# A change to a kernel

A Trainium2 kernel in Tile. Each change is traced through the code before it is run; then its result is given, and at the end why.

## The inputs

From the reference program:

~~~python
D_MODEL = 1024
BATCH = 1
SEQ = 512
DEPTH = 1
HEAD_DIM = 64
BLOCK = 128
N_META = 16
META_PAD = BLOCK - N_META
WINDOW = 128
ROPE_THETA = 10000.0
RMS_EPS = 1e-6
NEG_INF = -1e30
SWA_Q_HEADS = 16
SWA_KV_HEADS = 4
SWA_GROUP = SWA_Q_HEADS // SWA_KV_HEADS
SWA_WIDTH = SWA_Q_HEADS * HEAD_DIM
DIFF_HEADS = 8
DIFF_V_DIM = 2 * HEAD_DIM
DIFF_WIDTH = DIFF_HEADS * DIFF_V_DIM
D_FF = ((8 * D_MODEL // 3 + 255) // 256) * 256
QA_COLS = SWA_Q_HEADS * HEAD_DIM
KA_COLS = SWA_KV_HEADS * HEAD_DIM
VA_COLS = SWA_KV_HEADS * HEAD_DIM
QB_COLS = DIFF_HEADS * 2 * HEAD_DIM
KB_COLS = DIFF_HEADS * 2 * HEAD_DIM
VB_COLS = DIFF_WIDTH
GATE_COLS = 2 * D_MODEL
IN_COLS = QA_COLS + KA_COLS + VA_COLS + QB_COLS + KB_COLS + VB_COLS + GATE_COLS
kernel_name = "hybrid_swa_sink_diffattn_gated_encoder"
_drawn_inputs = setup_inputs
def setup_inputs(seed: int = 0) -> dict:
    key = jax.random.key(seed)
    ks = jax.random.split(key, 20)
    f32 = jnp.float32
    def nrm(k, shape, scale):
        return jax.random.normal(k, shape, f32) * scale
    def gain(k, shape):
        return 1.0 + 0.02 * jax.random.normal(k, shape, f32)
    return {
        "x": nrm(ks[0], (BATCH, SEQ, D_MODEL), 1.0),
        "meta_tokens": nrm(ks[1], (N_META, D_MODEL), 1.0),
        "pre_mix_gain": gain(ks[2], (DEPTH, D_MODEL)),
        "w_in": nrm(ks[3], (DEPTH, D_MODEL, IN_COLS), D_MODEL ** -0.5),
        "b_gate": nrm(ks[4], (DEPTH, GATE_COLS), 0.1),
        "attn_sink": nrm(ks[5], (DEPTH, SWA_Q_HEADS), 0.5),
        "lambda_q1": nrm(ks[6], (DEPTH, HEAD_DIM), 0.1),
        "lambda_k1": nrm(ks[7], (DEPTH, HEAD_DIM), 0.1),
        "lambda_q2": nrm(ks[8], (DEPTH, HEAD_DIM), 0.1),
        "lambda_k2": nrm(ks[9], (DEPTH, HEAD_DIM), 0.1),
        "diff_subln_gain": gain(ks[10], (DEPTH, DIFF_V_DIM)),
        "w_branch_swa": nrm(ks[11], (DEPTH, SWA_WIDTH, D_MODEL), SWA_WIDTH ** -0.5),
        "w_branch_diff": nrm(ks[12], (DEPTH, DIFF_WIDTH, D_MODEL), DIFF_WIDTH ** -0.5),
        "w_out": nrm(ks[13], (DEPTH, D_MODEL, D_MODEL), D_MODEL ** -0.5),
        "post_mix_gain": gain(ks[14], (DEPTH, D_MODEL)),
        "pre_ffn_gain": gain(ks[15], (DEPTH, D_MODEL)),
        "w_ffn_in": nrm(ks[16], (DEPTH, D_MODEL, 2 * D_FF), D_MODEL ** -0.5),
        "w_ffn_out": nrm(ks[17], (DEPTH, D_FF, D_MODEL), D_FF ** -0.5),
        "post_ffn_gain": gain(ks[18], (DEPTH, D_MODEL)),
    }
def setup_inputs(seed=0):
    import zlib
    import numpy as np
    out = dict(_drawn_inputs(seed))
    spreads = {}
    factors = {'attn_sink': 62.024,
     'lambda_k2': 8.0,
     'diff_subln_gain': 2.922,
     'post_mix_gain': 3.476,
     'pre_ffn_gain': 3.403,
     'post_ffn_gain': 17.949,
     'lambda_q1': 3.443}
    for name, (base, spread) in spreads.items():
        noise = np.random.default_rng([zlib.crc32(name.encode()), seed]).standard_normal(out[name].shape)
        drawn = base * np.exp(spread * noise) if base else spread * noise
        out[name] = __import__('jax').numpy.asarray(drawn.astype(out[name].dtype))
    for name, factor in factors.items():
        out[name] = (out[name] * factor).astype(out[name].dtype)
    return out
~~~

## The kernel

This version passes the check below. Parts that the changes do not touch are left out, as marked.

~~~python
from contextlib import ExitStack
import numpy as np
import concourse.bass as bass
import concourse.tile as tile
from concourse import mybir
F32 = mybir.dt.float32
F32R = mybir.dt.float32r
BF16 = mybir.dt.bfloat16
AF = mybir.ActivationFunctionType
ALU = mybir.AluOpType
AX = mybir.AxisListType
PSUM = bass.MemoryType.PSUM
P = 128
D = 1024
KT = D // P
NTOK = 512
NMETA = 16
EXT = NTOK + NMETA
HALF = EXT // 2
KX = EXT + NMETA
DFF = 2816
NFF = DFF // P
LAMBDA_INIT = 0.8 - 0.6 * 1.0
EPS = 1e-6
class Order:
    def __init__(self):
        self.t = 0.0
        self.flags = {}
        self.pend = []
    def flag(self, name):
        self.flags[name] = self.t
    def after(self, *names, lat=0.0):
        f = self.flags
        return lambda: max([f[n] for n in names], default=0.0) + lat if all(n in f for n in names) else None
    def later(self, delay, cost, fn):
        self.pend.append((self.t + delay, cost, fn))
# ... lines 37 to 74 left out
    def __init__(self, tag=None, mk=None):
        self.tag, self.mk, self.tile, self.slot = tag, mk, None, None
        self.users, self.writers, self.left = [], [], 0
    @property
    def t(self):
        if self.tile is None:
            self.tile = self.mk()
        return self.tile
class Task:
    def __init__(self, n, eng, cost, fn, prio, port, land):
        self.n, self.eng, self.cost, self.fn, self.prio, self.port, self.land = n, eng, cost, fn, prio, port, land
        self.deps, self.alloc, self.bufs, self.done, self.start = set(), [], [], None, None
class Plan:
    SLACK = {-1: 0.0, 0: 0.0, 1: 0.4, 2: 1.5, 3: 2.0, 4: 3.0, 5: 6.0, 6: 8.0, 7: 15.0}
    AFTER = dict(PE=0.22, ACT=0.07, DVE=0.07, POOL=0.12, SP=0.1)
    def __init__(self, tags):
        self.slots = {t: [0.0] * n for t, n in tags.items()}
        self.tasks, self.sigs, self.bufs, self.last = [], {}, [], {}
    def buf(self, tag=None, mk=None):
        b = Buf(tag, mk)
        self.bufs.append(b)
        return b
    def held(self, tag, tile):
        b = self.buf(tag)
        b.tile = tile
        b.slot = self.slots[tag].index(0.0)
        self.slots[tag][b.slot] = None
        return b
    def ready(self, b, t):
        k = Task(-1, "SP", 0.0, None, 0, False, 0.0)
        k.start = k.done = t
        b.writers.append(k)
# ... lines 107 to 133 left out
    def run(self):
# ... lines 135 to 138 left out
        while any(todo.values()):
            best = None
            for e, ks in todo.items():
# ... lines 142 to 168 left out
                if best is None or t < best[0]:
                    best = (t, k)
            assert best is not None, "tasks wait for each other: %s" % [
                (k.n, k.eng, k.fn.__qualname__, [b.tag for b in k.alloc]) for ks in todo.values() for k in ks
                if all(d.done is not None for d in k.deps)]
# ... lines 174 to 192 left out
def encoder(ctx, tc, I, out, dbg=None):
# ... lines 194 to 196 left out
    def dump(name, ap):
        if name in dbg:
            sp.dma_start(out=dbg[name], in_=ap)
    const = ctx.enter_context(tc.tile_pool(name="const", bufs=1))
    wp = ctx.enter_context(tc.tile_pool(name="wp", bufs=3))
    big = ctx.enter_context(tc.tile_pool(name="big", bufs=1))
    def sub_hi(lo, src, hi, eng=None):
        (eng or dve).tensor_tensor(out=lo, in0=src, in1=hi.bitcast(F32), op=ALU.subtract)
    def split(hi, lo, src, scale=None, eng=None):
        if scale is None:
            act.copy(out=hi, in_=src)
            sub_hi(lo, src, hi, eng)
        else:
            act.activation(out=hi, in_=src, func=AF.Copy, scale=scale)
            dve.scalar_tensor_tensor(out=lo, in0=src, scalar=scale, in1=hi.bitcast(F32),
                                     op0=ALU.mult, op1=ALU.subtract)
    nw = [0]
    def load_w(src, k=KT, dst=None):
        raw = wp.tile([P, k, D // k], F32, tag="wr", name="wr", bufs=RB)
        sp.dma_start(out=raw, in_=src.rearrange("p (k c) -> p k c", k=k))
        if dst is None:
            dst = [wp.tile([P, k, D // k], F32R, tag=t, name=t) for t in ("wh", "wl")]
        wh, wl = dst
# ... lines 220 to 226 left out
    def mm_t(n):
        return max(0.109, n / 2400.0 + 0.0135)
    def mm3(ps, a, b, first, last, **more):
        ah, al = a
        bh, bl = b
        pe.matmul(out=ps, lhsT=ah, rhs=bh, start=first, stop=False, **more)
        pe.matmul(out=ps, lhsT=ah, rhs=bl, start=False, stop=False, **more)
        pe.matmul(out=ps, lhsT=al, rhs=bh, start=False, stop=last, **more)
    def proj_g(ps, w, x, c0, c1):
        for k in range(KT):
            mm3(ps, (w[0][:, k, :], w[1][:, k, :]), (x[0][:, k, c0:c1], x[1][:, k, c0:c1]),
                k == 0, k == KT - 1)
            yield 3 * mm_t(c1 - c0), 0.0
    def proj(*a):
        for _ in proj_g(*a):
            pass
    def rsqrt_cols(pl, ss, n, scale, tag, extra=None, bufs=1):
        m = ss.shape[1]
        v, h, y, z = (pl.tile([P, m], F32, tag=tag + c, name=tag + c, bufs=bufs) for c in "vhyz")
        if extra is None:
            dve.tensor_scalar(out=v[:n], in0=ss, scalar1=scale, scalar2=EPS, op0=ALU.mult, op1=ALU.add)
        else:
            dve.scalar_tensor_tensor(out=v[:n], in0=ss, scalar=scale, in1=extra, op0=ALU.mult, op1=ALU.add)
        pool.tensor_tensor(out=y[:n], in0=v[:n], in1=mhalf[:n, 0:m], op=ALU.pow)
        dve.tensor_scalar(out=h[:n], in0=v[:n], scalar1=-0.5, scalar2=1.0, op0=ALU.mult, op1=ALU.mult)
        if m == 1:
            dve.scalar_tensor_tensor(out=z[:n], in0=y[:n], scalar=h[:n], in1=y[:n], op0=ALU.mult, op1=ALU.mult)
        else:
            dve.tensor_tensor(out=z[:n], in0=y[:n], in1=y[:n], op=ALU.mult)
            dve.tensor_tensor(out=z[:n], in0=z[:n], in1=h[:n], op=ALU.mult)
        dve.scalar_tensor_tensor(out=y[:n], in0=z[:n], scalar=1.5, in1=y[:n], op0=ALU.add, op1=ALU.mult)
        return y
    ident = const.tile([P, P], F32, name="ident")
    ones = const.tile([P, P], F32R, name="ones")
    vec = const.tile([P, 8 + 16 + 16 + 3], F32, name="vec")
    hb = const.tile([P, 16], F32, name="hb")
    nsink = const.tile([P, 16], F32, name="nsink")
    g08 = const.tile([P, 1], F32, name="g08")
    nlam = const.tile([P, 1], F32, name="nlam")
    qsc = const.tile([P, 1], F32, name="qsc")
    mhalf = const.tile([P, 8], F32, name="mhalf")
    epsc = const.tile([P, 1], F32, name="epsc")
    mgain = vec[:, 0:8]
    low, sign = vec[:, 41:42], vec[:, 42:43]
    zero = const.tile([P, 256], F32, name="zero")
    NB = 8
    LAT = dict(norm=8.32)
    RB = 3
    RT = 5
# ... lines 276 to 278 left out
    zp = ctx.enter_context(tc.tile_pool(name="zp", bufs=1))
    at = tc.tile_pool(name="at", bufs=1)
    atp = at.__enter__()
    rot = atp.tile([P, 3, EXT], F32, name="rot")
    rbc = atp.tile([P, EXT], F32, name="rbc")
    ps = ctx.enter_context(tc.tile_pool(name="ps", bufs=1, space=PSUM))
    swap = tc.tile_pool(name="sa", bufs=2, space=PSUM)
    sap = swap.__enter__()
    sd = []
    def s_one():
        return sap.tile([P, 512], F32, tag="Sw", name="Sw")
    def s_two(name):
        if not sd:
            swap.__exit__(None, None, None)
            sd.append(tc.tile_pool(name="sd", bufs=1, space=PSUM))
            sd.append(sd[0].__enter__())
        return sd[1].tile([P, 2, 512], F32, tag="S", name=name)
    def pr_t(n=512):
        t = ps.tile([P, 512], F32, tag="pr", name="pr", bufs=3)
        return t[:, 0:n]
    def tr_t():
        return ps.tile([P, 512], F32, tag="tr", name="tr", bufs=2)
    start = tc.manual_schedule(engines={mybir.EngineType.DVE, mybir.EngineType.Activation, mybir.EngineType.SP})
    start.__enter__()
    warm = atp.tile([P, P], BF16, tag="rt", name="warm", bufs=RT)
    dve.memset(warm, 0.0)
    wps = ps.tile([P, 512], F32, tag="av", name="wps")
    for _ in range(60):
        pe.matmul(out=wps[:, 0:P], lhsT=warm, rhs=warm, start=True, stop=True)
    xh = big.tile([P, KT, EXT], F32R, tag="xh", name="xh")
    xl = big.tile([P, KT, EXT], F32R, tag="xl", name="xl")
    X = (xh, xl)
    xn = big.tile([P, 4, D], F32, tag="t1", name="xn")
    xm = big.tile([NMETA, D], F32, tag="oh", name="xm")
    sp.dma_start(out=vec, in_=I["vec"])
    xr = [zp.tile([P, 2, EXT], F32, tag="kk", name="xr", bufs=4) for _ in range(4)]
    def x_load(k):
        sp.dma_start(out=xr[k // 2][:, k % 2], in_=I["xT"][k])
    def x_split(k):
        r = xr[k // 2][:, k % 2]
        act.activation(out=xh[:, k, :], in_=r, func=AF.Copy, scale=mgain[:, k:k + 1])
        dve.scalar_tensor_tensor(out=xl[:, k, :], in0=r, scalar=mgain[:, k:k + 1],
                                 in1=xh[:, k, :].bitcast(F32), op0=ALU.mult, op1=ALU.subtract)
    def w_half(w, n, h):
        if h == 0:
            w.extend([wp.tile([P, KT, P], F32, tag="wr", name="wr", bufs=RB),
                      wp.tile([P, KT, P], F32R, tag="wh", name="wh"), wp.tile([P, KT, P], F32R, tag="wl", name="wl")])
        ks = slice(h * KT // 2, (h + 1) * KT // 2)
        sp.dma_start(out=w[0][:, ks], in_=I["w_in"][n].rearrange("p (k c) -> p k c", k=KT)[:, ks])
        split(w[1][:, ks], w[2][:, ks], w[0][:, ks])
# ... lines 329 to 340 left out
    wV = load_w(I["w_in"][2], dst=[atp.tile([P, KT, P], F32R, tag="p", name="wV", bufs=2) for _ in range(2)])
# ... lines 342 to 352 left out
    onesf = atp.tile([P, P], F32, tag="rt", name="onesf", bufs=RT)
# ... lines 354 to 367 left out
    ss = const.tile([P, 5], F32, name="ss")
    pool.memset(ss, 1.0)
    for t in range(5):
        src, n = (xn[:, t], P) if t < 4 else (xm, NMETA)
        jk = atp.tile([P, D], BF16, tag="rt", name="jk", bufs=RT)
# ... lines 373 to 377 left out
    kraw = [atp.tile([P, EXT], F32, tag="q", name="kraw", bufs=8) for _ in range(2)]
# ... lines 379 to 383 left out
    rps = ps.tile([P, 512], F32, tag="av", name="rps")
    for t in range(4):
        rb = atp.tile([P, P], F32, tag="rt", name="rb", bufs=RT)
        dve.tensor_copy(out=rb, in_=rst[:, t:t + 1].broadcast_to([P, P]))
        pe.transpose(out=rps[:, t * P:(t + 1) * P], in_=rb, identity=ident)
    rb = atp.tile([P, P], F32, tag="rt", name="rb", bufs=RT)
# ... lines 390 to 396 left out
    lt = atp.tile([P, 4, 64], F32, tag="rt", name="lt", bufs=RT)
    sp.dma_start(out=lt, in_=I["lam"])
    lj = atp.tile([P, 2, 64], F32, tag="rt", name="lj", bufs=RT)
    ls = const.tile([P, 2], F32, name="ls")
# ... lines 401 to 406 left out
    bd1 = atp.tile([P, 512], F32R, tag="rt", name="bdm", bufs=RT)
    for c in range(2):
        pool.tensor_copy(out=bd1[:, c * 256:(c + 1) * 256], in_=zero)
    mk1 = atp.tile([P, 416], F32, tag="rt", name="mk1", bufs=RT)
    mk2 = atp.tile([P, 400], F32, tag="rt", name="mk2", bufs=RT)
# ... lines 412 to 417 left out
    def sb(tag, shape, dt, name, n, pool_=None):
        return buf(tag, lambda: (pool_ or atp).tile(shape, dt, tag=tag, name=name, bufs=n))
    def bank(tag, n, name):
        return buf(tag, lambda: ps.tile([P, 512], F32, tag=tag, name=name, bufs=n))
    nfill = [0]
    def weights(src, dep=()):
        nfill[0] += 1
        pr_ = 50 + nfill[0]
        wr = sb("wr", [P, KT, P], F32, "wr", RB, wp)
        wh, wl = (sb(t, [P, KT, P], F32R, t, 3, wp) for t in ("wh", "wl"))
# ... lines 428 to 435 left out
    def products(w, x, xb, c0, c1, dep=()):
        wh, wl = w
        pb = bank("pr", 3, "pr")
        for k in range(KT):
            T("PE", 3 * mm_t(c1 - c0),
              lambda k=k: mm3(pb.t[:, 0:c1 - c0], (wh.t[:, k, :], wl.t[:, k, :]),
                              (x[0][:, k, c0:c1], x[1][:, k, c0:c1]), k == 0, k == KT - 1),
              r=[wh, wl] + xb, w=[pb], dep=dep, prio=20 + nfill[0])
        return pb
    def rope_t(hl, pa, pb, c0, n, p0, o0, scale, more=False):
        ta = sb("ta", [P, 2, HALF], F32, "ta", 2)
        tb = sb("tb", [P, 2, HALF], F32, "tb", 1)
        m = 2 * n / 528.0
        def half(t, src, i):
            dve.tensor_tensor(out=t.t[:, :, 0:n], in0=src.t[:, p0:p0 + n].unsqueeze(1).broadcast_to([P, 2, n]),
                              in1=rot[:, i:i + 2, c0:c0 + n], op=ALU.mult)
        def low(o, n):
            dve.scalar_tensor_tensor(out=hl.t[:, :, 1, o:o + n], in0=ta.t[:, :, 0:n], scalar=scale,
                                     in1=hl.t[:, :, 0, o:o + n].bitcast(F32), op0=ALU.mult, op1=ALU.subtract)
        def high(o, n):
            act.activation(out=hl.t[:, :, 0, o:o + n], in_=ta.t[:, :, 0:n], func=AF.Copy, scale=scale)
# ... lines 457 to 461 left out
        parts = [(o0, n, m)] + [(EXT, NMETA, 0.06)] * more
# ... lines 463 to 466 left out
    def move(out, in_, r, w, dep=(), land=2.7):
        return T("SP", 0.6, lambda: sp.dma_start(out=out().bitcast(F32), in_=in_().bitcast(F32)), r=r, w=w, dep=dep,
                 prio=2, land=land)
    X_ = []
    w3 = [pl.held(t, x) for t, x in zip(("wh", "wl"), wV2)]
    def v_scaled(pv):
        vt = sb("vt", [P, EXT], F32, "VT", 1)
        for h in range(2):
            cs = slice(h * HALF, (h + 1) * HALF)
            T("DVE", 0.43, lambda h=h, cs=cs: dve.tensor_tensor(out=vt.t[:, cs], in0=pv[h].t[:, 0:HALF], in1=rbc[:, cs],
                                                               op=ALU.mult), r=[pv[h]], w=[vt], prio=4)
        return vt
    def v_transposed(vt, dep=(), rows=False):
# ... lines 480 to 489 left out
        def blocks():
            for b in range(4):
                pe.transpose(out=tr.t[:, b * P:(b + 1) * P], in_=vt.t[:, NMETA + b * P:NMETA + (b + 1) * P],
                             identity=ident)
        T("PE", 0.44, blocks, r=[vt], w=[tr], dep=dep, prio=8)
        return tr, tm
    def split_t(hi, lo, src, r, wh_, wl_, ca=0.59, cd=0.69, prio=1, chain=None):
        T("ACT", ca, lambda: act.copy(out=hi(), in_=src()), r=r, w=[wh_], prio=prio, chain=chain)
        T("DVE", cd, lambda: sub_hi(lo(), src(), hi()), r=r + [wh_], w=[wl_], prio=prio)
    VS, VM = [], []
# ... lines 500 to 502 left out
        src = lambda: tr.t.rearrange("p (b g e) -> p b g e", b=4, g=2)
# ... lines 504 to 513 left out
    oh = big.tile([P, KT, NTOK], F32R, tag="oh", name="oh")
    ol = big.tile([P, KT, NTOK], F32R, tag="ol", name="ol")
    OH = [buf() for _ in range(16)]
    Sw2 = [s_one(), s_one()]
    S0 = pl.held("S", Sw2)
    aTm = atp.tile([P, 512], F32R, tag="am", name="aTm")
    for c in range(2):
        act.copy(out=aTm[:, c * 256:(c + 1) * 256], in_=zero)
    AM = buf()
    BD = [AM, pl.held("rt", bd1)]
    MK = [pl.held("rt", t) for t in (mk1, mk2)]
    PV = [pl.held("tr", t) for t in pV]
    for b in MK:
        pl.ready(b, 5.0)
    ROT = buf()
    T("DVE", 1.84, lambda: dve.tensor_tensor(out=rot, in0=rot, in1=rbc.unsqueeze(1).broadcast_to([P, 3, EXT]),
                                             op=ALU.mult), w=[ROT], prio=5)
    KB = []
    KR = [buf(None, lambda t=t: t) for t in kraw]
    hk = sb("hl", [P, 2, 2, KX], F32R, "hl", 1, zp)
    for s in range(2):
        rope_t(hk, KR[0], KR[1], s * HALF, HALF, s * HALF, s * HALF, 1.0, more=(s == 0))
    for g in range(4):
        K = sb("kk", [P, 2, KX], F32R, "KK", 4, zp)
# ... lines 538 to 541 left out
    BLK = [
# ... lines 543 to 547 left out
    QS, PT, HH = {}, {}, {}
    Ssteps, Ttr = {}, {}
    def small(shape, name):
        b = buf(None, lambda: atp.tile([P] + shape, F32, tag=name, name=name, bufs=4))
        return b
# ... lines 553 to 557 left out
        hl = sb("hl", [P, 2, 2, KX], F32R, "hl", 1, zp)
# ... lines 559 to 567 left out
    def s_swa(u):
# ... lines 569 to 573 left out
        ph = [buf() for _ in range(4)]
# ... lines 575 to 579 left out
        for hh in range(4):
            h = 4 * g + hh
            S = buf("Sh")
            def prod(hh=hh, S=S):
                for x in range(2):
                    pe.matmul(out=Sw2[S.slot][:, 0:nk], lhsT=QS[g][hh].t[:, i * P:(i + 1) * P],
                              rhs=KB[g].t[:, x, r0:r1], start=(x == 0), stop=(x == 1))
# ... lines 587 to 602 left out
    def t_swa(u):
        g, i = divmod(u, 4)
        blocks = BLK[i][2]
        pt, ph = PT[u], HH[u]
        O = bank("av", 1, "O")
# ... lines 608 to 627 left out
            def trans(o=o, tr=tr):
                for hh in range(4):
                    pe.transpose(out=tr.t[:, hh * P:(hh + 1) * P], in_=pt.t[:, hh, o:o + P], identity=ident)
# ... lines 631 to 653 left out
    T1 = [buf() for _ in range(KT)]
    t1 = big.tile([P, KT, NTOK], F32, tag="t1", name="t1")
    tanhs = []
    def gate(j):
        pg = products(weights(I["w_in"][36 + j]), X, X_, NMETA, EXT)
        T("DVE", 0.69, lambda: dve.tensor_tensor(out=t1[:, j, :], in0=pg.t, in1=rbc[:, NMETA:EXT], op=ALU.mult),
          r=[pg], w=[T1[j]], prio=4)
        tanhs.append(T("ACT", 0.73, lambda: act.activation(out=t1[:, j, :], in_=t1[:, j, :], func=AF.Tanh, scale=0.5,
                                                           bias=hb[:, j:j + 1]), w=[T1[j]], prio=7))
    heads = {}
    def qk(h):
# ... lines 665 to 668 left out
        hl = sb("hl", [P, 2, 2, KX], F32R, "hl", 1, zp)
# ... lines 670 to 674 left out
        for c in range(2):
            K = sb("kk", [P, 2, EXT], F32R, "Kd", 4, zp)
            Q = sb("q", [P, EXT], F32R, "Qd", 8)
# ... lines 678 to 688 left out
    def vd(h):
# ... lines 690 to 695 left out
        V = sb("v", [P, 2, 4, P], F32R, "Vd", 2)
        src = lambda: tr.t.rearrange("p (b e) -> p b e", b=4)
# ... lines 698 to 703 left out
    def s_diff(h):
        hd = heads[h]
        Q, K = hd["Q"], hd["K"]
# ... lines 707 to 709 left out
        A = [buf() for _ in range(4)]
        nm, den, rc = (small([2, 4], n) for n in ("nm", "den", "rc"))
        hd["S"] = []
        for c in range(2):
            for i in range(4):
                S = buf("S", lambda: s_two("Sd"))
                def prod(c=c, i=i, S=S):
                    for s in range(2):
                        for x in range(2):
                            pe.matmul(out=S.t[:, s, 0:HALF], lhsT=Q[c].t[:, i * P:(i + 1) * P],
                                      rhs=K[c].t[:, x, s * HALF:(s + 1) * HALF], start=(x == 0), stop=(x == 1))
# ... lines 721 to 744 left out
    def t_diff(h):
        hd = heads[h]
        a, A, V, m = hd["a"], hd["A"], hd["V"], hd["m"]
        O = bank("av", 1, "Od")
# ... lines 749 to 753 left out
            def trans(o=o, kk=kk, tr=tr):
                for i in range(4):
                    pe.transpose(out=tr.t[0:kk, i * P:(i + 1) * P], in_=a[i]()[:, o:o + kk], identity=ident)
# ... lines 757 to 765 left out
            def high(kb=kb, ah=ah):
                for x in range(2):
                    pe.matmul(out=O.t, lhsT=V.t[:, x, kb], rhs=ah.t, start=(kb == 0 and x == 0), stop=False)
# ... lines 769 to 778 left out
        def sums():
            pe.matmul(out=mp.t, lhsT=ones, rhs=sh.t, start=True, stop=False)
            pe.matmul(out=mp.t, lhsT=ones, rhs=sl.t, start=False, stop=True)
# ... lines 782 to 796 left out
        def hi():
            if not dd:
                dd.append(big.tile([P, KT, NTOK], F32R, tag="oh", name="dh"))
                dd.append(big.tile([P, KT, NTOK], F32R, tag="ol", name="dl"))
            act.copy(out=dd[0][:, h, :], in_=ob.t)
        D_ = buf()
# ... lines 803 to 805 left out
    def behind(ins, before):
        for b in before:
            tc.add_manual_dep(ins.ins, b.ins.name,
                              mybir.DependencyInfo(mybir.DependencyClass.NoSync, mybir.DependencyReason.DATA),
                              reason="table set")
    def b1(j):
        pb = products(weights(I["w_bs"][j], Ttr[14][-1:]), (oh, ol), OH, 0, NTOK)
        B1.append(T("DVE", 0.69, lambda: dve.scalar_tensor_tensor(out=t1[:, j, :], in0=t1[:, j, :], scalar=1.0, in1=pb.t,
                                                                  op0=ALU.add, op1=ALU.mult),
                    r=[pb], w=[T1[j]], prio=4))
    def gate2(js, tag, n, early, dep):
        z = sb(tag, [P, len(js), NTOK], F32, "z2", n, zp)
        for x, j in enumerate(js):
            pg = products(weights(I["w_in"][44 + j], early), X, X_, NMETA, EXT, dep)
            def ev(x=x, j=j, pg=pg):
                z2[j] = z.t[:, x, :]
                dve.tensor_tensor(out=z2[j], in0=pg.t, in1=rbc[:, NMETA:EXT], op=ALU.mult)
            T("DVE", 0.69, ev, r=[pg], w=[], keep=[z], prio=4)
# ... lines 824 to 871 left out
    mh = big.tile([P, KT, NTOK], F32R, tag="xh", name="mh")
    ml = big.tile([P, KT, NTOK], F32R, tag="xl", name="ml")
    at.__exit__(None, None, None)
    tl = ctx.enter_context(tc.tile_pool(name="tl", bufs=1))
    def bd_products(b, ks):
        for k in ks:
            mm3(b[1], (b[0][0][:, k, :], b[0][1][:, k, :]), (dh[:, k, :], dl[:, k, :]), k == 0, k == KT - 1)
# ... lines 879 to 890 left out
    def acc_t():
        n = nb["acc"] % 4
        nb["acc"] += 1
        if n < 2:
            return tr_t()
        if n == 2:
            nb["S"] = s_two("acc")
        return nb["S"][:, n - 2]
    def wk_t():
        nb["wk"] += 1
        return pr_t() if nb["wk"] % 4 else ps.tile([P, 512], F32, tag="av", name="wk")
    gb = [zp.tile([P, D], F32, tag="kk", name="gb", bufs=4) for n in range(2)]
    xrow = zp.tile([P, 2, D], F32, tag="hl", name="xrow")
    h2 = big.tile([P, 4, D], F32, tag="t1", name="h2")
    uh = big.tile([P, KT, NTOK], F32R, tag="oh", name="uh")
    ul = big.tile([P, KT, NTOK], F32R, tag="ol", name="ul")
    U = (uh, ul)
    def two(tag, n, name):
        return tl.tile([P, 2, 512], F32R, tag=tag, name=name, bufs=n)
    woh = tl.tile([P, 16, 512], F32R, tag="T", name="woh").rearrange("p (k s) c -> p k s c", s=2)
# ... lines 911 to 913 left out
    def wout(k):
        if k == 0:
            wts[0] = load_w(I["w_out"][0], k=2)
            return
        raw = wp.tile([P, 2, 512], F32, tag="wr", name="wr", bufs=RB)
        sp.dma_start(out=raw, in_=I["w_out"][k].rearrange("p (k c) -> p k c", k=2))
        wts[k] = woh[:, k - 1], wol[k - 1]
        split(*wts[k], raw)
    accs = {}
    def out_step(t, k, first, last):
        ts = slice(t * P, (t + 1) * P)
        for s in range(2):
            mm3(accs[t][s], (mh[:, k, ts], ml[:, k, ts]), (wts[k][0][:, s], wts[k][1][:, s]), first, last)
# ... lines 927 to 949 left out
    def m_norm():
        for t in range(4):
# ... lines 952 to 958 left out
            sq2 = tl.tile([P, 2], F32, tag="sq2", name="sq2", bufs=2)
            for s in range(2):
                jk = tl.tile([P, D], BF16, tag="up", name="jk2", bufs=2)
# ... lines 962 to 969 left out
            s3 = tl.tile([P, 1], F32, tag="s3", name="s3", bufs=2)
            jk = tl.tile([P, D], BF16, tag="up", name="jk3", bufs=2)
# ... lines 972 to 976 left out
            for s in range(2):
# ... lines 978 to 984 left out
                if not uT:
                    uT.extend(zp.tile([P, 4, 256], F32, tag="kk", name="uT", bufs=4) for _ in range(2))
                if t == 2 and s == 0:
                    x = big.tile([P, KT, 256], F32, tag="xl", name="uT")
# ... lines 989 to 992 left out
    NSPLIT = 3
    NPLAIN = 5
    hf = {}
    def hid(j):
        x = j // KT if j < 2 * KT else 2 + (j - 2 * KT) // 2
        if x not in hf:
            hf[x] = (big.tile([P, KT, NTOK], F32, tag=("xh", "xl")[x], name="hid") if x < 2 else
                     tl.tile([P, 2, 512], F32, tag="hr", name="hid", bufs=3))
        return hf[x][:, j - KT * x if x < 2 else j % 2, :]
    def ffn_in(j, c0, c1):
        n = c1 - c0
        wg = load_w(I["w_fi"][j])
        wu = load_w(I["w_fi"][NFF + j])
        pg, pu = (x[:, 0:n] for x in ((tr_t(), tr_t()) if j == NPLAIN - 1 else (wk_t(), wk_t())))
        yield from proj_g(pg, wg, U, c0, c1)
        yield from proj_g(pu, wu, U, c0, c1)
        sg = tl.tile([P, NTOK], F32, tag="sg", name="sg", bufs=2)[:, 0:n]
        act.activation(out=sg, in_=pg, func=AF.Silu)
        dve.tensor_tensor(out=hid(j)[:, c0:c1], in0=sg, in1=pu, op=ALU.mult)
    mid.run([m_norm(), m_out()])
    TM = tl.tile([P, 4, 2, 4, 256], F32R, tag="T", name="TM")
    B11, B21, B12, B22 = uT
    def combine(i, x, y, op):
        t = tl.tile([P, 4, 256], F32, tag="sx", name="tf", bufs=4)
        dve.tensor_tensor(out=t, in0=x, in1=y, op=op)
        split(TM[:, i, 0], TM[:, i, 1], t)
        return t
    t1_ = combine(0, B12, B11, ALU.subtract)
    t2_ = combine(1, B22, t1_, ALU.subtract)
    combine(2, B22, B12, ALU.subtract)
    combine(3, B21, t2_, ALU.subtract)
    def u_part(k, c):
        return [x[:, 4 * k:4 * k + 4, 256 * c:256 * c + 256] for x in U]
    RHS = [u_part(0, 0), u_part(1, 0), u_part(1, 1), *((TM[:, i, 0], TM[:, i, 1]) for i in (3, 0, 1, 2))]
    nx = [0]
    def pair():
        nx[0] += 1
        return zp.tile([P, 2, 512], F32R, tag="kk", name="sx", bufs=4) if nx[0] % 2 else two("sx", 4, "sx")
    def prep(j):
        g = wp.tile([P, KT, P], F32, tag="wr", name="wg", bufs=RB)
        u = wp.tile([P, KT, P], F32, tag=("wh", "wl")[j % 2], name="wu")
        for t, n in ((g, j), (u, NFF + j)):
            sp.dma_start(out=t, in_=I["w_fi"][n].rearrange("p (k c) -> p k c", k=KT))
        g = g.rearrange("p k c -> p (k c)")
        u = u.rearrange("p k c -> p (k c)")
        gh, gl = (wp.tile([P, D], F32R, tag=t, name=t) for t in ("wh", "wl"))
        act.copy(out=gh, in_=g)
        S = zp.tile([P, 4, 512], F32, tag="hl", name="S")
        g1, g2, u1, u2 = g[:, 0:512], g[:, 512:], u[:, 0:512], u[:, 512:]
        dve.tensor_tensor(out=S[:, 0], in0=u1, in1=u2, op=ALU.add)
        dve.tensor_tensor(out=S[:, 1], in0=S[:, 0], in1=g1, op=ALU.subtract)
        sub_hi(gl, g, gh)
        dve.tensor_tensor(out=S[:, 2], in0=g1, in1=u1, op=ALU.subtract)
        dve.tensor_tensor(out=S[:, 3], in0=g2, in1=S[:, 1], op=ALU.subtract)
        ha, la, uu, hb_, lb = (pair() for _ in range(5))
        split(ha, la, S[:, 0:2])
        split(uu[:, 0], uu[:, 1], u2)
        split(hb_, lb, S[:, 2:4])
        return [(gh[:, 0:512], gl[:, 0:512]), (gh[:, 512:], gl[:, 512:]), (hb_[:, 1], lb[:, 1]), (uu[:, 0], uu[:, 1]),
                (ha[:, 0], la[:, 0]), (ha[:, 1], la[:, 1]), (hb_[:, 0], lb[:, 0])]
    def product(o, n, lhs, first=True):
        lhs, rhs = [x.rearrange("p (k c) -> p k c", k=4) for x in lhs[n - 1]], RHS[n - 1]
        for k in range(4):
            mm3(o, (lhs[0][:, k], lhs[1][:, k]), (rhs[0][:, k], rhs[1][:, k]), first and k == 0, k == 3,
                skip_group_check=not first)
    def finish(j, w, X_, ZW, s12, up):
        product(ZW[:, 256:512], 3, w, first=False)
        gated(j, ZW, s12, up)
    def gated(j, ZW, s12, up):
        sg = tl.tile([P, NTOK], F32, tag="sg", name="sg", bufs=2)
        dve.tensor_tensor(out=sg, in0=ZW, in1=s12, op=ALU.add)
        act.activation(out=sg, in_=sg, func=AF.Silu)
        dve.tensor_tensor(out=hid(j), in0=sg, in1=up, op=ALU.mult)
    NC = NFF // 2
    NH = 4
    PLAIN = range(2 * NH, NC)
    tags = iter(("wr", "wh", "wl") * 3 + ("wr",) * 3 + ("wr", "wh", "wl", "wh", "wl", "wh", "wl", "wr", "wr") * 12)
    def slot(dt=F32R):
        t = next(tags)
        return wp.tile([P, 2, 512], dt, tag=t, name="f" + t, bufs=RB)
    def w_fo(dst, s, c):
        sp.dma_start(out=dst, in_=I["w_fo"][s * NC + c].rearrange("p (k c) -> p k c", k=2))
    def streamed(s, c):
        raw = slot(F32)
        w_fo(raw, s, c)
        return raw
    hq = []
    quad = {}
    def quadrants():
        b = tl.tile([P, 16, 512], F32, tag="T", name="b21")
        quad[21], quad[12] = b[:, 0:KT], b[:, KT:]
        quad[11] = big.tile([P, KT, 512], F32, tag="oh", name="b11")
        quad[22] = big.tile([P, KT, 512], F32, tag="ol", name="b22")
        for q in ((21,), (12, 11), (22,)):
            for c in range(NH):
                for x in q:
                    w_fo(quad[x][:, 2 * c:2 * c + 2], x % 10 - 1, (x // 10 - 1) * NH + c)
    sets, aset, Ssum = {}, {}, []
    BEHIND = {(2, 2): [("T1", 0)], (2, 3): [("T1", 1)],
              (5, 1): [("T2", 0), ("S2", 0)], (5, 3): [("T2", 1), ("S2", 1)], (6, 1): [("S4", 0)], (6, 2): [("S4", 1)],
              (3, 1): [("T3", 0)], (3, 2): [("T3", 1)], (7, 1): [("T4", 0)], (7, 3): [("T4", 1)]}
    def a_split(ph, h, src):
        tag = ("sx", "kk")[h]
        hi, lo = ((tl if tag == "sx" else zp).tile([P, 4, 256], F32R, tag=tag, name="fa", bufs=4) for _ in range(2))
        split(hi, lo, src)
        aset[ph, h] = hi, lo
    def b_split(ph, c, src):
        hi, lo = slot(), slot()
        split(hi, lo, src)
        sets[ph, c] = hi, lo
    def parts(h):
        ks = slice(4 * h, 4 * h + 4)
        return [hq[x][:, ks, y * 256:(y + 1) * 256] for x in range(2) for y in range(2)]
    def add(what, h):
        ks = slice(4 * h, 4 * h + 4)
        a11, a21, a12, a22 = parts(h)
        t, b12, b21, b22 = (quad[x][:, ks] if quad else None for x in (11, 12, 21, 22))
        if not Ssum:
            Ssum.append(zp.tile([P, KT, 256], F32, tag="hl", name="fS"))
        S = Ssum[0][:, ks]
        o, x, y = dict(S1=(S, a21, a22), S2=(S, S, a11), S3=(a21, a11, a21), S4=(a12, a12, S),
                       T1=(t, b12, t), T2=(t, b22, t), T3=(b12, b22, b12), T4=(b21, b21, t))[what]
        dve.tensor_tensor(out=o, in0=x, in1=y, op=ALU.add if what == "S1" else ALU.subtract)
    def f_prep(ph, c):
        h = c // 2
        b = {1: None, 2: 21, 5: 11, 6: 11, 3: 22, 7: 12, 4: 21}[ph]
        b_split(ph, c, quad[b][:, 2 * c:2 * c + 2] if b else streamed(0, c))
        if c % 2 == 0:
            a11, a21, a12, a22 = parts(h)
            a_split(ph, h, {1: a11, 2: a12, 3: a12, 4: a22, 7: a21}.get(ph) if ph not in (5, 6) else
                    Ssum[0][:, 4 * h:4 * h + 4])
        for what in BEHIND.get((ph, c), ()):
            add(*what)
    def f_step(o, ph, c, start):
        (ah, al), (bh, bl) = aset[ph, c // 2], sets[ph, c]
        for t in range(2):
            for k in range(2):
                x, ts = 2 * (c % 2) + k, slice(t * P, (t + 1) * P)
                mm3(o[t], (ah[:, x, ts], al[:, x, ts]), (bh[:, k], bl[:, k]), start and c == 0 and k == 0,
                    c == NH - 1 and k == 1, skip_group_check=True)
    prev = None
    w = prep(NPLAIN)
    for j in range(NPLAIN, NFF):
        nw_ = prep(j + 1) if j + 1 < NFF else None
        X2, ZW = wk_t()[:, 0:256], wk_t()
        s12 = tl.tile([P, 512], F32, tag="s12", name="s12", bufs=2)
        up = tl.tile([P, 512], F32, tag="up", name="up", bufs=2)
        u3 = tl.tile([P, 256], F32, tag="u3", name="u3", bufs=2)
# ... lines 1141 to 1148 left out
        product(ZW[:, 256:512], 5, w)
        if prev and nw_ is not None:
            finish(*prev)
        product(X2, 7, w, first=False)
        act.copy(out=u3, in_=X2)
        dve.tensor_tensor(out=up[:, 256:512], in0=ZW[:, 256:512], in1=u3, op=ALU.add)
        if nw_ is None:
            hq.extend(hf[x] for x in range(2))
            for c in range(3):
                f_prep(1, c)
            finish(*prev)
        prev = (j, w, X2, ZW, s12, up)
        w = nw_
    product(prev[2], 4, prev[1], first=False)
    product(prev[3][:, 256:512], 3, prev[1], first=False)
# ... lines 1164 to 1166 left out
    FX = [wk_t(), wk_t()]
    f_prep(1, 3)
    for h in range(2):
        add("S1", h)
    f_step(FX, 1, 0, True)
    f_step(FX, 1, 1, True)
    quadrants()
    gb2 = [tl.tile([P, 512], F32, tag="s12", name="gb2", bufs=2) for _ in range(2)]
    for s in range(2):
        sp.dma_start(out=gb2[s], in_=I["gains"][:, 2, s * 512:(s + 1) * 512])
    fo = tl.tile([P, 2, 4], F32, name="fo")
    sd[0].__exit__(None, None, None)
    fzp = ctx.enter_context(tc.tile_pool(name="fz", bufs=2, space=PSUM))
    FZ = [fzp.tile([P, 512], F32, tag="FZ", name="FZ") for _ in range(2)]
    FW3 = [tr_t(), tr_t()]
    snap, ph_, wps_ = {}, {}, {}
    def hid_split(c):
        if 0 not in ph_:
            x = big.tile([P, KT, 512], F32R, tag="ol", name="ph")
            y = zp.tile([P, 4, 512], F32R, tag="hl", name="ph")
            for n, z in enumerate((x[:, 0:4], x[:, 4:8], y)):
                ph_[n] = z[:, 0:2], z[:, 2:4]
        hi, lo = ph_[c - PLAIN[0]]
        split(hi, lo, hf[2 + c - PLAIN[0]])
    def p_prep(s, c):
        raw = streamed(s, c)
        hi, lo = slot(), slot()
        split(hi, lo, raw)
        wps_[s, c] = hi, lo
        if s == 1:
            hid_split(c)
            if c > PLAIN[0]:
                add("S3", c - PLAIN[0] - 1)
    def p_step(o, t, s, c, last):
        hi, lo = ph_[c - PLAIN[0]]
        w, ts = wps_[s, c], slice(t * P, (t + 1) * P)
        for k in range(2):
            mm3(o, (hi[:, k, ts], lo[:, k, ts]), (w[0][:, k], w[1][:, k]), False, last and k == 1,
                skip_group_check=True)
    def snapshot(n, src, tag):
        snap[n] = [tl.tile([P, 512], F32, tag=tag, name="snap", bufs=2) for _ in range(2)]
        for t in range(2):
            act.copy(out=snap[n][t], in_=src[t])
    def square(t, s, src):
        jk = tl.tile([P, 512], BF16, tag="u3", name="jk4", bufs=2)
        act.activation(out=jk, in_=src, func=AF.Square, accum_out=fo[:, s, t:t + 1])
    f = []
    def early(t, src, add):
        if not f:
            f.append(big.tile([P, 4, D], F32, tag="xh", name="f"))
        y = f[0][:, t, 512:]
        dve.tensor_tensor(out=y, in0=src, in1=add, op=ALU.add)
        square(t, 0, y)
        dve.tensor_tensor(out=y, in0=y, in1=gb2[1], op=ALU.mult)
        dve.tensor_scalar(out=fo[:, 0, t:t + 1], in0=fo[:, 0, t:t + 1], scalar1=1.0 / D, scalar2=EPS,
                          op0=ALU.mult, op1=ALU.add)
    steps = [(ph, c) for ph in (1, 2, 5, 6, 3) for c in range(NH)] + [("s1", c) for c in PLAIN] + \
        [(ph, c) for ph in (7, 4) for c in range(NH)] + [("s0", c) for c in PLAIN]
    ready = [4]
    FW5 = [wk_t(), wk_t()]
    def prep_to(n):
        while ready[0] < min(n, len(steps)):
            ph, c = steps[ready[0]]
            f_prep(ph, c) if isinstance(ph, int) else p_prep(int(ph[1]), c)
            ready[0] += 1
    dest = {1: FX, 2: FZ, 5: FW5, 6: FX, 3: FW3, 7: FX, 4: FX}
    for i, (ph, c) in enumerate(steps):
        if i < 2:
            continue
        prep_to(i + (2 if i < 4 or not isinstance(ph, int) else 3))
        if ph == "s0":
            continue
        if ph == "s1":
            for t in range(4):
                p_step((FW3 + FW5)[t], t, 1, c, c == PLAIN[-1])
            continue
        f_step(dest[ph], ph, c, ph in (1, 5))
        if (ph, c) == (1, 3):
            gated(prev[0], *prev[3:])
        if ph == 7 and c < 2:
            early(c, FW3[c], snap[5][c])
        if ph == 4 and c < 2:
            early(c + 2, FW5[c], snap[7][c])
        if c == NH - 1:
            if ph in (1, 6):
                for t in range(2):
# ... lines 1253 to 1255 left out
    f = f[0]
    for t in range(4):
        o = (FZ + FX)[t]
        for c in PLAIN:
            p_step(o, t, 0, c, c == PLAIN[-1])
        square(t, 1, o)
        r = rsqrt_cols(tl, fo[:, 1, t:t + 1], P, 1.0 / D, "r3", extra=fo[:, 0, t:t + 1], bufs=2)
        dve.tensor_tensor(out=f[:, t, 0:512], in0=o, in1=gb2[0], op=ALU.mult)
        for x in range(2):
            cx = slice(x * 512, (x + 1) * 512)
            dve.scalar_tensor_tensor(out=f[:, t, cx], in0=f[:, t, cx], scalar=r, in1=h2[:, t, cx],
                                     op0=ALU.mult, op1=ALU.add)
            sp.dma_start(out=out[t * P:(t + 1) * P, cx], in_=f[:, t, cx])
    start.__exit__(None, None, None)
    manual.__exit__(None, None, None)
def _tiles(w, cols):
    w = w[:, cols].reshape(KT, P, -1, P)
    return np.ascontiguousarray(w.transpose(2, 1, 0, 3)).reshape(-1, P, D)
# ... lines 1274 to 1287 left out
def prepare(**a):
# ... lines 1289 to 1299 left out
    d["w_fi"] = _tiles(a["w_ffn_in"][0], np.arange(2 * DFF))
    fo = a["w_ffn_out"][0].reshape(NFF // 2, 2, P, 2, 512)
    d["w_fo"] = f(fo.transpose(3, 0, 2, 1, 4)).reshape(NFF, P, D)
    d["vec"] = f(np.concatenate([
        a["pre_mix_gain"][0].reshape(8, P).T, a["b_gate"][0].reshape(16, P).T,
# ... lines 1305 to 1312 left out
    cs, sn = (np.tile(fn(ang), (4, 1)).astype(np.float32) for fn in (np.cos, np.sin))
# ... lines 1314 to 1316 left out
    big = np.float32(1e30)
    L = np.where(k >= q, 0, big).astype(np.float32)
    R = np.where(k <= q, 0, big).astype(np.float32)
    Z = lambda n: np.zeros((P, n), np.float32)
# ... lines 1321 to 1323 left out
def build(nc, arrays, tile_mod, dbg_shapes=()):
    I = {}
    for n, v in arrays.items():
        I[n] = nc.dram_tensor(f"in_{n}_dram", v.shape, mybir.dt.from_np(v.dtype), kind="ExternalInput").ap()
    out = nc.dram_tensor("out_0_dram", (NTOK, D), F32, kind="ExternalOutput").ap()
    dbg = {n: nc.dram_tensor(f"dbg_{n}", s, F32, kind="ExternalOutput").ap() for n, s in dbg_shapes}
    with tile_mod.TileContext(nc, schedule_with_timeline_sim=True) as tc:
        with ExitStack() as ctx:
            encoder(ctx, tc, I, out, dbg)
def kernel(**inputs):
    import concourse.bacc as _bacc
    import concourse.tile as _tile
    from concourse.bass_utils import run_bass_kernel_spmd as _run
    d = prepare(**inputs)
    nc = _bacc.Bacc("TRN2", target_bir_lowering=False, num_devices=1, dynamic_dma_scratch_size=1024)
    build(nc, d, _tile)
    r = _run(nc, [{f"in_{n}_dram": v for n, v in d.items()}], core_ids=[0])
    return r.results[0]["out_0_dram"].reshape(1, NTOK, D)
~~~

## The check

Each version is built for the chip and then run in the instruction-level simulator with its race detector on. The run must end, and the outputs must be finite and agree with the reference within bounds. A version can fail by a data race, a semaphore race, a deadlock, NaN or inf, wrong values, a read of memory that it has not written, or a refusal by the build. The simulator fills memory that was never written with NaN and refuses most reads of bytes that still belong to an earlier tile. Tile gives a tile its slot at its first write; tiles of one tag take their slots in the order in which the code first writes them, while other ready work may be reordered; a deadlock over slots is found when the kernel is built.

## Change 1, to the kernel above

~~~diff
--- before.py
+++ after.py
@@ -1066,7 +1066,7 @@
     NC = NFF // 2
     NH = 4
     PLAIN = range(2 * NH, NC)
-    tags = iter(("wr", "wh", "wl") * 3 + ("wr",) * 3 + ("wr", "wh", "wl", "wh", "wl", "wh", "wl", "wr", "wr") * 12)
+    tags = iter(("wr", "wh", "wl") * 2 + ("wh", "wl", "wr", "wr") + ("wr", "wh", "wl", "wh", "wl", "wh", "wl", "wr", "wr") * 12)
     def slot(dt=F32R):
         t = next(tags)
         return wp.tile([P, 2, 512], dt, tag=t, name="f" + t, bufs=RB)
@@ -1080,17 +1080,20 @@
     quad = {}
     def quadrants():
         b = tl.tile([P, 16, 512], F32, tag="T", name="b21")
-        quad[21], quad[12] = b[:, 0:KT], b[:, KT:]
-        quad[11] = big.tile([P, KT, 512], F32, tag="oh", name="b11")
-        quad[22] = big.tile([P, KT, 512], F32, tag="ol", name="b22")
-        for q in ((21,), (12, 11), (22,)):
-            for c in range(NH):
-                for x in q:
-                    w_fo(quad[x][:, 2 * c:2 * c + 2], x % 10 - 1, (x // 10 - 1) * NH + c)
+        x = big.tile([P, KT, 512], F32, tag="oh", name="b11")
+        y = big.tile([P, KT, 512], F32, tag="ol", name="b22")
+        quad[21], quad[12] = [b[:, 0:4], b[:, 4:8]], [b[:, 8:12], b[:, 12:16]]
+        quad[11].insert(0, x[:, 0:4])
+        quad[22] = [y[:, 0:4], y[:, 4:8]]
+        Ssum.append(x[:, 4:8].rearrange("p k (a c) -> p (k a) c", a=2))
+    def fetch(*what):
+        for q, c in what:
+            w_fo(chunk(q, c), q % 10 - 1, (q // 10 - 1) * NH + c)
+    def chunk(q, c):
+        if q == 11 and len(quad[q]) == 1:
+            return quad[q][0][:, 2 * c - 4:2 * c - 2]
+        return quad[q][c // 2][:, 2 * (c % 2):2 * (c % 2) + 2]
     sets, aset, Ssum = {}, {}, []
-    BEHIND = {(2, 2): [("T1", 0)], (2, 3): [("T1", 1)],
-              (5, 1): [("T2", 0), ("S2", 0)], (5, 3): [("T2", 1), ("S2", 1)], (6, 1): [("S4", 0)], (6, 2): [("S4", 1)],
-              (3, 1): [("T3", 0)], (3, 2): [("T3", 1)], (7, 1): [("T4", 0)], (7, 3): [("T4", 1)]}
     def a_split(ph, h, src):
         tag = ("sx", "kk")[h]
         hi, lo = ((tl if tag == "sx" else zp).tile([P, 4, 256], F32R, tag=tag, name="fa", bufs=4) for _ in range(2))
@@ -1103,26 +1106,40 @@
     def parts(h):
         ks = slice(4 * h, 4 * h + 4)
         return [hq[x][:, ks, y * 256:(y + 1) * 256] for x in range(2) for y in range(2)]
-    def add(what, h):
-        ks = slice(4 * h, 4 * h + 4)
-        a11, a21, a12, a22 = parts(h)
-        t, b12, b21, b22 = (quad[x][:, ks] if quad else None for x in (11, 12, 21, 22))
-        if not Ssum:
-            Ssum.append(zp.tile([P, KT, 256], F32, tag="hl", name="fS"))
-        S = Ssum[0][:, ks]
-        o, x, y = dict(S1=(S, a21, a22), S2=(S, S, a11), S3=(a21, a11, a21), S4=(a12, a12, S),
-                       T1=(t, b12, t), T2=(t, b22, t), T3=(b12, b22, b12), T4=(b21, b21, t))[what]
-        dve.tensor_tensor(out=o, in0=x, in1=y, op=ALU.add if what == "S1" else ALU.subtract)
-    def f_prep(ph, c):
-        h = c // 2
-        b = {1: None, 2: 21, 5: 11, 6: 11, 3: 22, 7: 12, 4: 21}[ph]
-        b_split(ph, c, quad[b][:, 2 * c:2 * c + 2] if b else streamed(0, c))
-        if c % 2 == 0:
-            a11, a21, a12, a22 = parts(h)
-            a_split(ph, h, {1: a11, 2: a12, 3: a12, 4: a22, 7: a21}.get(ph) if ph not in (5, 6) else
-                    Ssum[0][:, 4 * h:4 * h + 4])
-        for what in BEHIND.get((ph, c), ()):
-            add(*what)
+    def add(what, x):
+        if what in ("T1", "T2"):
+            t = chunk(11, x)
+            dve.tensor_tensor(out=t, in0=chunk(12 if what == "T1" else 22, x), in1=t, op=ALU.subtract)
+            return
+        a11, a21, a12, a22 = parts(x)
+        t, b12, b21, b22 = (quad[q][x] for q in (11, 12, 21, 22))
+        S = Ssum[0][:, 4 * x:4 * x + 4]
+        o, a, b = dict(S1=(S, a21, a22), S2=(S, S, a11), S3=(a21, a11, a21), S4=(a12, a12, S),
+                       T3=(b12, b22, b12), T4=(b21, b21, t))[what]
+        dve.tensor_tensor(out=o, in0=a, in1=b, op=ALU.add if what == "S1" else ALU.subtract)
+    def make(op):
+        what, ph, x = op
+        if what == "B":
+            q = {1: 11, 2: 21, 5: 11, 6: 11, 3: 22, 7: 12, 4: 21}[ph]
+            b_split(ph, x, streamed(0, x) if ph == 1 and x < 2 else chunk(q, x))
+        elif what == "A":
+            a11, a21, a12, a22 = parts(x)
+            a_split(ph, x, {1: a11, 2: a12, 3: a12, 4: a22, 7: a21}.get(ph) if ph not in (5, 6) else
+                    Ssum[0][:, 4 * x:4 * x + 4])
+        elif what == "W":
+            raw = streamed(ph, x)
+            hi, lo = slot(), slot()
+            split(hi, lo, raw)
+            wps_[ph, x] = hi, lo
+        elif what == "H":
+            hid_split(x)
+        else:
+            add(what, x)
+    PREP = """B20 A20 B21 T1.0 B22 A21 A50 T1.1 B23 T1.2 B50 T1.3 A51 B51 S2.0 T2.0 T2.1 B52 S2.1 B53 T2.2 T2.3 A60 B60
+        B61 S4.0 B62 A61 S4.1 B63 A30 B30 B31 T3.0 B32 A31 T3.1 B33 W18 H8 W19 H9 S3.0 W1a Ha S3.1
+        A70 B70 B71 T4.0 A71 B72 B73 T4.1 A40 B40 B41 A41 B42 B43 W08 W09 W0a"""
+    PREP = [(x[:2], 0, int(x[3])) if "." in x else (x[0], int(x[1]), int(x[2], 16)) if len(x) == 3 else
+            (x[0], 0, int(x[1], 16)) for x in PREP.split()]
     def f_step(o, ph, c, start):
         (ah, al), (bh, bl) = aset[ph, c // 2], sets[ph, c]
         for t in range(2):
@@ -1134,6 +1151,9 @@
     w = prep(NPLAIN)
     for j in range(NPLAIN, NFF):
         nw_ = prep(j + 1) if j + 1 < NFF else None
+        if nw_ is None:
+            quad[11] = [zp.tile([P, 4, 512], F32, tag="hl", name="b11")]
+            fetch((11, 2), (11, 3))
         X2, ZW = wk_t()[:, 0:256], wk_t()
         s12 = tl.tile([P, 512], F32, tag="s12", name="s12", bufs=2)
         up = tl.tile([P, 512], F32, tag="up", name="up", bufs=2)
@@ -1154,8 +1174,8 @@
         dve.tensor_tensor(out=up[:, 256:512], in0=ZW[:, 256:512], in1=u3, op=ALU.add)
         if nw_ is None:
             hq.extend(hf[x] for x in range(2))
-            for c in range(3):
-                f_prep(1, c)
+            for op in "B10 A10 B11 A11 B12".split():
+                make((op[0], 1, int(op[2])))
             finish(*prev)
         prev = (j, w, X2, ZW, s12, up)
         w = nw_
@@ -1165,12 +1185,14 @@
     start.__enter__()
     act.copy(out=prev[5][:, 0:256], in_=prev[2])
     FX = [wk_t(), wk_t()]
-    f_prep(1, 3)
+    make(("B", 1, 3))
+    quadrants()
+    fetch((21, 0), (21, 1), (12, 0), (11, 0), (21, 2), (12, 1), (11, 1), (21, 3), (12, 2), (12, 3),
+          *((22, c) for c in range(NH)))
     for h in range(2):
         add("S1", h)
     f_step(FX, 1, 0, True)
     f_step(FX, 1, 1, True)
-    quadrants()
     gb2 = [tl.tile([P, 512], F32, tag="s12", name="gb2", bufs=2) for _ in range(2)]
     for s in range(2):
         sp.dma_start(out=gb2[s], in_=I["gains"][:, 2, s * 512:(s + 1) * 512])
@@ -1181,22 +1203,13 @@
     FW3 = [tr_t(), tr_t()]
     snap, ph_, wps_ = {}, {}, {}
     def hid_split(c):
-        if 0 not in ph_:
+        n = c - PLAIN[0]
+        if n == 0:
             x = big.tile([P, KT, 512], F32R, tag="ol", name="ph")
-            y = zp.tile([P, 4, 512], F32R, tag="hl", name="ph")
-            for n, z in enumerate((x[:, 0:4], x[:, 4:8], y)):
-                ph_[n] = z[:, 0:2], z[:, 2:4]
-        hi, lo = ph_[c - PLAIN[0]]
-        split(hi, lo, hf[2 + c - PLAIN[0]])
-    def p_prep(s, c):
-        raw = streamed(s, c)
-        hi, lo = slot(), slot()
-        split(hi, lo, raw)
-        wps_[s, c] = hi, lo
-        if s == 1:
-            hid_split(c)
-            if c > PLAIN[0]:
-                add("S3", c - PLAIN[0] - 1)
+            ph_[0], ph_[1] = ((x[:, y:y + 2], x[:, y + 2:y + 4]) for y in (0, 4))
+        elif n == 2:
+            ph_[2] = two("hr", 3, "ph"), two("hr", 3, "ph")
+        split(*ph_[n], hf[2 + n])
     def p_step(o, t, s, c, last):
         hi, lo = ph_[c - PLAIN[0]]
         w, ts = wps_[s, c], slice(t * P, (t + 1) * P)
@@ -1214,26 +1227,25 @@
     def early(t, src, add):
         if not f:
             f.append(big.tile([P, 4, D], F32, tag="xh", name="f"))
-        y = f[0][:, t, 512:]
-        dve.tensor_tensor(out=y, in0=src, in1=add, op=ALU.add)
-        square(t, 0, y)
-        dve.tensor_tensor(out=y, in0=y, in1=gb2[1], op=ALU.mult)
-        dve.tensor_scalar(out=fo[:, 0, t:t + 1], in0=fo[:, 0, t:t + 1], scalar1=1.0 / D, scalar2=EPS,
-                          op0=ALU.mult, op1=ALU.add)
+        dve.tensor_tensor(out=add, in0=src, in1=add, op=ALU.add)
+        square(t, 0, add)
+        dve.tensor_tensor(out=f[0][:, t, 512:], in0=add, in1=gb2[1], op=ALU.mult)
     steps = [(ph, c) for ph in (1, 2, 5, 6, 3) for c in range(NH)] + [("s1", c) for c in PLAIN] + \
         [(ph, c) for ph in (7, 4) for c in range(NH)] + [("s0", c) for c in PLAIN]
-    ready = [4]
     FW5 = [wk_t(), wk_t()]
+    done, queue = set(), list(PREP)
     def prep_to(n):
-        while ready[0] < min(n, len(steps)):
-            ph, c = steps[ready[0]]
-            f_prep(ph, c) if isinstance(ph, int) else p_prep(int(ph[1]), c)
-            ready[0] += 1
+        for ph, c in steps[4:n]:
+            need = [("B", ph, c), ("A", ph, c // 2)] if isinstance(ph, int) else [("W", int(ph[1]), c), ("H", 0, c)]
+            while not all(x in done for x in need):
+                make(queue[0])
+                done.add(queue.pop(0))
     dest = {1: FX, 2: FZ, 5: FW5, 6: FX, 3: FW3, 7: FX, 4: FX}
     for i, (ph, c) in enumerate(steps):
         if i < 2:
             continue
-        prep_to(i + (2 if i < 4 or not isinstance(ph, int) else 3))
+        ahead = 4 if isinstance(ph, int) else 3
+        prep_to(i + (2 if ph in (5, 6, 7) and c == NH - 1 else ahead))
         if ph == "s0":
             continue
         if ph == "s1":
@@ -1241,7 +1253,7 @@
                 p_step((FW3 + FW5)[t], t, 1, c, c == PLAIN[-1])
             continue
         f_step(dest[ph], ph, c, ph in (1, 5))
-        if (ph, c) == (1, 3):
+        if (ph, c) == (3, 0):
             gated(prev[0], *prev[3:])
         if ph == 7 and c < 2:
             early(c, FW3[c], snap[5][c])
@@ -1253,14 +1265,16 @@
                     act.copy(out=(FZ if ph == 1 else FW3)[t], in_=FX[t])
             elif ph in (5, 7):
                 snapshot(ph, FW5 if ph == 5 else FX, "sg" if ph == 5 else "up")
+            prep_to(i + ahead)
     f = f[0]
+    dve.tensor_scalar(out=fo[:, 0], in0=fo[:, 0], scalar1=1.0 / D, scalar2=EPS, op0=ALU.mult, op1=ALU.add)
     for t in range(4):
         o = (FZ + FX)[t]
         for c in PLAIN:
             p_step(o, t, 0, c, c == PLAIN[-1])
         square(t, 1, o)
+        dve.tensor_tensor(out=f[:, t, 0:512], in0=o, in1=gb2[0], op=ALU.mult)
         r = rsqrt_cols(tl, fo[:, 1, t:t + 1], P, 1.0 / D, "r3", extra=fo[:, 0, t:t + 1], bufs=2)
-        dve.tensor_tensor(out=f[:, t, 0:512], in0=o, in1=gb2[0], op=ALU.mult)
         for x in range(2):
             cx = slice(x * 512, (x + 1) * 512)
             dve.scalar_tensor_tensor(out=f[:, t, cx], in0=f[:, t, cx], scalar=r, in1=h2[:, t, cx],
~~~

### Trace

1. The hunks in the diff's order.
 - `tags`: new order of the `wr`/`wh`/`wl` slots (3 slots each).
 - `quadrants`, `fetch`, `chunk`: b21/b12 in tag `T`; half of b11 and the S buffer in `oh`; the other half of b11 in `hl`; b22 in `ol`.
 - `BEHIND` and `f_prep` give way to `add` by chunk, `make` and the list `PREP`.
 - Last trip of the j loop: `quad[11]` starts as one `hl` tile, with two DMAs.
 - `hid_split`: the third pair `ph_[2]` moves from `hl` to `hr`.
 - `early`: works in place in `add`; the scale of `fo` is done once later.
 - `prep_to`: driven by needs, with new lookahead.
 - `gated(prev[0], *prev[3:])` moves from step (1, 3) to step (3, 0).
 - Tail: two instructions swapped; a further `prep_to` at phase ends.

2. Tags, by hand. `B10` takes wr (raw), wh, wl; `B11` the same; `B12` takes wh, wl; `B13` takes wr, wr. The ring then runs wr wh wl wh wl wh wl wr wr: `B20` is wr, wh; `B21` wl, wh; `B22` wl, wh; `B23` wl, wr. `B20`'s wh reuses `B10`'s high part, read by step (1,0), written before the loop passes `i < 2`. `B22`'s wh reuses `B12`'s high part, read at i=2, and `B22` is made at i=3 (`prep_to(7)`). About 76 entries are drawn of 10 + 108 = 118, so the iterator does not run out. The start of the ring holds.

3. `quad[11]` before and after `quadrants()`. While the list has one entry, `chunk(11, 2)` gives `[:, 0:2]` and `chunk(11, 3)` gives `[:, 2:4]`, exactly what `fetch((11, 2), (11, 3))` writes and `B12`, `B13` read. After `insert(0, x[:, 0:4])`, chunk 2 is `quad[11][1][:, 0:2]`: the same bytes. `fetch` for 11 passes s=0 and chunk c, the place `streamed(0, c)` used in phase 1. The `hl` slot's earlier user is `S` of `prep(21)`, called one trip before and read only there. Names and bytes agree.

4. `Ssum`: `x[:, 4:8]` rearranged is [P, 8, 256], first written by `add("S1", h)` after `quadrants()`; `A50` reads it later. The writer precedes the reader.

5. `PREP` parsing: "W1a" gives ("W", 1, 10), "Ha" gives ("H", 0, 10), "T1.0" gives ("T1", 0, 0). The needs in `prep_to` use the same forms, so nothing is looked for that the list lacks.

6. `ph_[2] = two("hr", 3, "ph"), two("hr", 3, "ph")`: the tag has 3 slots, held by hf[2], hf[3], hf[4]. The new pair takes those of hf[2] and hf[3], whose last readers are `H8` and `H9`, earlier in the list. `Ha` reads hf[4], which holds `hid(20)` and `hid(21)`. Who writes `hid(21)`? Only `gated(21, ...)`. Step indices: phase 1 is 0–3, 2 is 4–7, 5 is 8–11, 6 is 12–15, 3 is 16–19, s1 is 20–22. `Ha` is made at i=19 (`prep_to(23)`), and `gated` is written at i=16, so the written order is right.

7. SP: `gb2` uses tag `s12`, two slots, the second held by the `s12` of j=21 until `gated` reads it. SP stands on that DMA until i=16. The next SP work is `W18`, made at i=17; all quadrant fetches are written earlier. This alone closes no circle.

8. What else does the move of `gated` delay? It begins with `sg = tl.tile([P, NTOK], F32, tag="sg", name="sg", bufs=2)` and `dve.tensor_tensor(out=sg, in0=ZW, in1=s12, op=ALU.add)`. A later user of `sg` is `snapshot(ph, FW5 if ph == 5 else FX, "sg" if ph == 5 else "up")`, which makes two tiles of tag `sg`, bufs=2, at step (5, 3), i=11.
 Before the change the order of first writes in the tag was: sg of j=20, sg of j=21 (i=3), snap[5][0], snap[5][1] (i=11). Each snapshot waited for a Silu and a multiply already written.
 After the change it is: sg of j=20, snap[5][0], snap[5][1] (i=11), sg of j=21 (i=16). With two slots, the sg of j=21 needs snap[5][0] to be released.

9. Who releases snap[5][0]? Its last accessors are in `early(0, FW3[0], snap[5][0])` at step (7, 0), i=23: the in-place add, `square`, and the multiply by `gb2[1]`. On DVE the add and the multiply stand after `gated`, which waits for them. `start` lists DVE among its manual engines, and `start.__enter__()` stands before this region.

10. Could another order of ready work break the circle? `early(0)` reads `FW3[0]` after the s1 steps, which add into it with `p_step((FW3 + FW5)[t], t, 1, c, ...)`. The s1 step for c=10 reads `ph_[2]`, made by `Ha` from hf[4], which includes `hid(21)`. `hid(21)` is written by `gated`, whose `sg` needs the slot of snap[5][0], which `early(0)` releases. So the circle is: gated → hid(21) → Ha → s1 on FW3[0] → early(0) → release of snap[5][0] → gated. It consists of data and the slot rule, so no reordering of ready work opens it.

11. A second circle, through PSUM. `wk_t` rotates over four banks (three `pr`, one `av`). By the printed calls, X2 and ZW of j=21 are followed by the two of `FX`, then `FW5`, which falls on the banks of X2 and ZW. Step (5, 0) writes `FW5[1]` at i=8 and needs ZW released by `gated`'s add at i=16. Before it on DVE stands `A30`, whose `sx` slots are those of `A50`, read by steps (5, 0) and (5, 1). That too is a wait for itself with DVE in order. Lines 1141–1148 and 1164–1166 are left out; the finding in step 10 does not need them.

12. The remaining places. `early` in place: `square` reads `add` before the multiply reads it, and neither writes it again. `fo[:, 0]` is scaled once over four columns, all written by then. The swap of `rsqrt_cols` and the multiply shares only reads.

13. Weighing: the addresses, names and ring are sound by the printed lines. The move of `gated` past `snapshot(5)` gives the two-slot tag `sg` a third tile while both snapshots still wait for what that tile produces. This holds on every schedule and should be met when the slots are assigned, so the build is expected to report a deadlock before any simulation.

Verdict before the run: it deadlocks (chance of passing: 3 in 100).

### Result

The version deadlocked.

~~~text
DeadlockException: Deadlock detected!
Tile gb2_9437 (needed by I-9439, InstDMACopy from kernel.py::1198) is waiting for a slot of tag 's12' of pool 'tl' (bufs=2); all of that tag's slots are held by gb2_9436, s12_9239.
Tile wk_9450 (needed by I-9587, InstMatmult from kernel.py::232) is waiting for a slot of tag 'av' of pool 'ps' (bufs=1); all of that tag's slots are held by wk_9238.
Tile fwr_9600 (needed by I-9602, InstTensorTensor from kernel.py::204) is waiting for a slot of tag 'wr' of pool 'wp' (bufs=3); all of that tag's slots are held by fwr_9520, fwr_9521, fwr_9599.
If the tiles on a line above must be live at the same time, raise bufs= for their tag or give some of them another tag.
  line 1353, in kernel: build(nc, d, _tile)
  line 1344, in build: with tile_mod.TileContext(nc, schedule_with_timeline_sim=True) as tc:
~~~

## Trying a fix

Steps 8 to 11 found the fault. s12_9239 and wk_9238 match step 7's s12 and step 11's ZW, held until gated at (3, 0). Matmul I-9587 matches step (5, 0). The wr order gives fwr_9520 and fwr_9521 to B50, fwr_9599 and fwr_9600 to B60, waiting for that step.

~~~diff
--- before.py
+++ after.py
@@ -1254,5 +1254,5 @@
             continue
         f_step(dest[ph], ph, c, ph in (1, 5))
-        if (ph, c) == (3, 0):
+        if (ph, c) == (1, 3):
             gated(prev[0], *prev[3:])
         if ph == 7 and c < 2:
~~~

With `gated` at (1, 3), the first writes in `sg` come before both snapshots, and ZW, `s12` and `up` are released before step (5, 0), `gb2[1]` and the snapshots of phase 7 need them. Counting the new ring by hand finds no circle: W09's low part waits for step (4, 2), and W1a's parts for steps (3, 2) and (3, 3), but none of those products needs them. The left-out lines and the new order of preparation remain the risk. Chance of passing: 85 in 100.

The patched version passed the check.

The run confirms that writing `gated` at (1, 3) removes the deadlock in the check; it was not run on a chip. It does not separate the circles, since the patch removes each of them; the message reports the one through `wr` and PSUM, so "Steps 8 to 11 found the fault" holds at most for step 11. The sentence that `s12` is released before `gb2[1]` needs it is also false: that DMA is written before the loop, so SP waits there until `gated` at index 3, which is harmless because all quadrant fetches are written earlier. "fwr_9599 and fwr_9600 to B60, waiting for that step" is false of `fwr_9599`: it holds a slot; `fwr_9600` waits. The patch cures the fault and keeps the rest of the change, but gives up the delay of `gated`. Step (2, 0) should serve too, untested.

## Why change 1 failed

When all slots of its tag are held, a tile gets one only after a holder is released, and on a manually ordered engine a release cannot come from an instruction behind the one that waits. The message shows tiles waiting in this way; `start` lists DVE. In the failing version `B60`, made at index 9 by `prep_to(13)`, waits on DVE for a `wr` slot held by `B50`'s parts, which step (5, 0) must read first. That step needs for `FW5[1]` the bank that ZW holds, and ZW is released by `gated`, written at index 16, behind `B60` on DVE. The passing kernel was protected by its order: `gated` stood at index 3, ahead of step (5, 0) at index 8 and of the preparation of phase 6.

On a chip. The build stops while the instructions are being ordered, so no program exists and nothing reaches a chip.

The trace in hindsight. The forecast of a deadlock was right, but the circle ranked first, in steps 8 to 10 (tag `sg`), is not the one reported: no `sg` tile is listed. It does follow from the code, but no run tested it alone. The patched version writes `gated` at index 3, ahead of the snapshots at index 11, so it lacks that circle.

Step 11 came closest: it named `FW5[1]`, ZW and the PSUM banks. The DVE wait that stops first is `B60`'s low part at index 9, before `A30` at index 13 (`prep_to(17)`). Step 2 ended its slot-by-slot count at `B23`, short of it. Step 7's `s12` wait is confirmed.

To carry over. When a consumer is moved later in a manually ordered engine's stream, list every slot its inputs and outputs hold or need, and check whether any instruction now written before it waits, directly or through another engine, for one of those slots or for its result.
